# A change to a kernel

A Trainium2 kernel in raw Bass. Each change is traced through the code before it is run; then its result is given, and at the end why.

## The inputs

From the reference program:

~~~python
D_MODEL = 1024
BATCH = 1
SEQ = 512
DEPTH = 1
HEAD_DIM = 64
HEADS_PER_GROUP = 4
DILATION_GROUPS = ((128, 1), (512, 4), (2048, 16))
N_GROUPS = len(DILATION_GROUPS)
N_ATTN_HEADS = N_GROUPS * HEADS_PER_GROUP
ATTN_WIDTH = N_ATTN_HEADS * HEAD_DIM
ATTN_OUT_WIDTH = HEADS_PER_GROUP * HEAD_DIM
QUERY_BLOCK = 128
CONV_WIDTH = D_MODEL // 2
CONV_KERNEL = 31
N_BRANCHES = 2
SPLIT_POINTS = (ATTN_WIDTH, 2 * ATTN_WIDTH, 3 * ATTN_WIDTH, 3 * ATTN_WIDTH + 2 * CONV_WIDTH)
IN_COLS = 3 * ATTN_WIDTH + 2 * CONV_WIDTH + N_BRANCHES * D_MODEL
N_BUCKETS = 32
MAX_DISTANCE = 2048
N_EXPERTS = 16
N_EXPERT_GROUPS = 4
EXPERTS_PER_GROUP = N_EXPERTS // N_EXPERT_GROUPS
TOP_K = 2
D_FF_EXPERT = D_MODEL
MOE_BLOCK = 128
ALPHA = (2 * DEPTH) ** 0.25
BETA = (8 * DEPTH) ** -0.25
LN_EPS = 1e-5
kernel_name = "hybrid_dilated_attn_conformer_grouped_moe_deepnorm"
_drawn_inputs = setup_inputs
def setup_inputs(seed: int = 0) -> dict:
    key = jax.random.key(seed)
    ks = jax.random.split(key, 18)
    f32 = jnp.float32
    def nrm(k, shape, fan_in, scale=1.0):
        return jax.random.normal(k, shape, f32) * (scale * fan_in ** -0.5)
    def gain(k, shape):
        return 1.0 + 0.02 * jax.random.normal(k, shape, f32)
    def small(k, shape):
        return 0.02 * jax.random.normal(k, shape, f32)
    x = jax.random.normal(ks[0], (BATCH, SEQ, D_MODEL), f32)
    w_in = nrm(ks[1], (DEPTH, D_MODEL, IN_COLS), D_MODEL)
    w_in = w_in.at[..., 2 * ATTN_WIDTH:3 * ATTN_WIDTH].multiply(BETA)
    return {
        "x": x,
        "w_in": w_in,
        "w_attn_out": nrm(ks[2], (DEPTH, ATTN_OUT_WIDTH, D_MODEL), ATTN_OUT_WIDTH),
        "w_conv_out": nrm(ks[3], (DEPTH, CONV_WIDTH, D_MODEL), CONV_WIDTH),
        "w_o": nrm(ks[4], (DEPTH, D_MODEL, D_MODEL), D_MODEL, BETA),
        "conv_w": nrm(ks[5], (DEPTH, CONV_KERNEL, CONV_WIDTH), CONV_KERNEL),
        "conv_b": small(ks[6], (DEPTH, CONV_WIDTH)),
        "conv_ln_g": gain(ks[7], (DEPTH, CONV_WIDTH)),
        "conv_ln_b": small(ks[8], (DEPTH, CONV_WIDTH)),
        "ln_mix_g": gain(ks[9], (DEPTH, D_MODEL)),
        "ln_mix_b": small(ks[10], (DEPTH, D_MODEL)),
        "expert_w_gate_up": nrm(ks[11], (DEPTH, N_EXPERTS, D_MODEL, 2 * D_FF_EXPERT), D_MODEL, BETA),
        "expert_w_down": nrm(ks[12], (DEPTH, N_EXPERTS, D_FF_EXPERT, D_MODEL), D_FF_EXPERT, BETA),
        "ln_ffn_g": gain(ks[13], (DEPTH, D_MODEL)),
        "ln_ffn_b": small(ks[14], (DEPTH, D_MODEL)),
        "router_w": nrm(ks[15], (D_MODEL, N_EXPERTS), D_MODEL),
        "rel_bias": 0.5 * jax.random.normal(ks[16], (N_BUCKETS, N_ATTN_HEADS), f32),
    }
def setup_inputs(seed=0):
    import zlib
    import numpy as np
    out = dict(_drawn_inputs(seed))
    spreads = {}
    factors = {'conv_b': 6.404,
     'conv_ln_g': 25.363,
     'conv_ln_b': 64.631,
     'ln_ffn_g': 20.876,
     'ln_ffn_b': 21.752,
     'rel_bias': 20.761,
     'ln_mix_b': 2.702,
     'w_attn_out': 3.86}
    for name, (base, spread) in spreads.items():
        noise = np.random.default_rng([zlib.crc32(name.encode()), seed]).standard_normal(out[name].shape)
        drawn = base * np.exp(spread * noise) if base else spread * noise
        out[name] = __import__('jax').numpy.asarray(drawn.astype(out[name].dtype))
    for name, factor in factors.items():
        out[name] = (out[name] * factor).astype(out[name].dtype)
    return out
~~~

## The kernel

This version passes the check below. Parts that the changes do not touch are left out, as marked.

~~~python
from contextlib import ExitStack
import math
import numpy as np
import concourse.bass as bass
from concourse import mybir
F32 = mybir.dt.float32
F32R = mybir.dt.float32r
I32 = mybir.dt.int32
ALU = mybir.AluOpType
ACT = mybir.ActivationFunctionType
AX = mybir.AxisListType
P = 128
D = 1024
S = 512
NT = S // P
KT = D // P
HD = 64
# ... lines 18 to 20 left out
GW = HPG * HD
# ... lines 22 to 24 left out
TAPS = 31
NBUCKET = 32
MAXDIST = 2048
NE = 16
EG = 4
FF = D
ALPHA = 2.0 ** 0.25
# ... lines 32 to 34 left out
CH = 2048
CC = CH // KT
RM, HM = 3, 2
RE = 16
GU, DN = 8, 4
TAB = 32
MAXOV = TAB - 1 - NE
HALF = P // 2
# ... lines 43 to 79 stand in the diff
    for half in range(2):
        out += [("in", u0 + half * CC), ("in", u0 + CW + half * CC)]
# ... lines 82 to 90 left out
NM = len(CHUNKS)
# ... lines 92 to 116 left out
    plan, at = {}, 0
# ... lines 118 to 129 left out
def build(nc, x, w_in, w_attn_out, w_conv_out, w_o, conv_w, conv_b, conv_ln_g, conv_ln_b,
# ... lines 131 to 133 left out
    with ctx:
        base = (nc.sbuf_base + 63) // 64 * 64
        KB = 1024
        def at(name, shape, dt, kb):
            return nc.alloc_sbuf_tensor_at(name, shape, dt, offset=base + int(kb * KB)).ap()
        def sem(name):
            return ctx.enter_context(nc.semaphore(name))
# ... lines 141 to 147 left out
        x1 = at("x1", [P, NT, D], F32, 88)
# ... lines 149 to 158 left out
        xt = at("xt", [P, NT, D], F32, 144)
# ... lines 160 to 168 left out
        csil = at("csil", [P, 2, S], F32, 128)
        RAW_KB = (184.5, 160, 168.5, 176.5, 152, 40, 48, 32, 56, 72, 64, 80, 0, 8, 16, 24)
        raw_e = [at(f"raw_e{s}", [P, CH], F32, RAW_KB[s]) for s in range(RE)]
        xe = [at(f"xe{s}", [P, D], F32, (104, 108)[s]) for s in range(2)]
# ... lines 173 to 188 stand in the diff
        small = [194.5]
        def tiny(name, shape, dt=F32):
            n = int(np.prod(shape[1:])) * 4
            t = at(name, shape, dt, small[0])
            small[0] += (n + 31) // 32 * 32 / KB
            return t
        ident = tiny("ident", [P, P])
# ... lines 196 to 226 left out
        gb = tiny("gb", [P, 2, KT])
# ... lines 228 to 235 left out
        rows = tiny("rows", [P, NT, 2, 2], I32)
        etf = tiny("etf", [P, TAB + 1])
        eti = tiny("eti", [P, TAB + 1], I32)
        idf = tiny("idf", [P, 2])
        idz = tiny("idz", [P, 2])
        gidx = tiny("gidx", [P, 1], I32)
        sidx = tiny("sidx", [P, 1], I32)
        empty = tiny("empty", [P, 2 * TAB], I32)
        slots = tiny("slots", [P, 2 * TAB], I32)
        rwg = tiny("rwg", [P, KT, NE])
        lsT = at("lsT", [HPG, NG, S], F32, 112)
        lsR = at("lsR", [STACK, NG, S], F32R, 104)
        pairs_r = at("pairs_r", [STACK, 2, P], F32R, 110)
        mxT = at("mxT", [HPG, S], F32, 118)
        assert base + small[0] * KB <= nc.sbuf_usable_end, small
# ... lines 251 to 257 stand in the diff
        raw_in_m = [sem(f"raw_in_m{s}") for s in range(RM)]
        SHARED = {5: 1, 6: 2, 7: 0}
        raw_in = [raw_in_m[SHARED[s]] if s in SHARED else sem(f"raw_in{s}") for s in range(RE)]
        M_USES = [len(range(SHARED[s], NM, RM)) if s in SHARED else 0 for s in range(RE)]
        front_in, front_hi, front_lo = sem("front_in"), sem("front_hi"), sem("front_lo")
        hi_ready, lo_ready = sem("hi_ready"), sem("lo_ready")
        chunk_used = sem("chunk_used")
# ... lines 265 to 277 left out
        att_t, pt_evac, att_o, o_evac = sem("att_t"), sem("pt_evac"), sem("att_o"), sem("o_evac")
        ln_den, lse_ready, lse_T, mixv, mix_exp, mix_F, mixc, aT_sum, aT_hi, aT_ready = (
            sem(n) for n in ("ln_den", "lse_ready", "lse_T", "mixv", "mix_exp", "mix_F", "mixc", "aT_sum", "aT_hi",
                             "aT_ready"))
        cT_done, cstat, cnorm, cb_T, c_silu, c_hi, c_ready = (
# ... lines 283 to 290 stand in the diff
        ln1_scaled, ln1_gain = sem("ln1_scaled"), sem("ln1_gain")
        rwv, rw_sum, nmr_ready = sem("rwv"), sem("rw_sum"), sem("nmr_ready")
        row_T, row_sb, x1n_out = (sem(n) for n in ("row_T", "row_sb", "x1n_out"))
        fin_w, fin_0, fin_last = sem("fin_w"), sem("fin_0"), sem("fin_last")
        pool_set, lnf_in = sem("pool_set"), sem("lnf_in")
        idv, sel_blk, idx_mm = (sem(n) for n in ("idv", "sel_blk", "idx_mm"))
        xe_in = [sem(f"xe_in{s}") for s in range(2)]
        xe_late, second, xe_T, xt_ready = (sem(n) for n in ("xe_late", "second", "xe_T", "xt_ready"))
        silu_done, he_ready, he_T, hT_ready = (sem(n) for n in ("silu_done", "he_ready", "he_T", "hT_ready"))
        yc_ready, ye_ready, y_late, ye_free = (sem(n) for n in ("yc_ready", "ye_ready", "y_late", "ye_free"))
# ... lines 301 to 304 left out
        fin_s, fin_a, fv, fin_ready, lgv, crstd, lrstd, frstd, csd, lsd, fsd = (
            sem(n) for n in ("fin_s", "fin_a", "fv", "fin_ready", "lgv", "crstd", "lrstd", "frstd", "csd", "lsd", "fsd"))
        out_st = sem("out_st")
        win_v = w_in.rearrange("a (k p) c -> p (a k) c", p=P)
        wco_v = w_conv_out.rearrange("a (k p) c -> p (a k) c", p=P)
# ... lines 310 to 319 stand in the diff
            kind, c = CHUNKS[n]
# ... lines 321 to 329 left out
        def in_tiles(tile, n):
# ... lines 331 to 338 stand in the diff
            def fetch(slot, src):
                dst = raw_e[slot]
# ... lines 341 to 352 stand in the diff
            sp.dma_start(ident, c_square[0]).then_inc(sq_in, 16)
            for t in range(NT):
                sp.dma_start(xt[:, t], x_v[:, t]).then_inc(token_in[t], 16)
            for n in range(NM):
# ... lines 357 to 368 left out
                dst, src = in_tiles(raw_m[n % RM], n), mixer_source(n)
                if n == 0:
                    sp.dma_start(dst[:, 0:FRONT], src[:, 0:FRONT]).then_inc(front_in, 16)
                    dst, src = dst[:, FRONT:], src[:, FRONT:]
# ... lines 373 to 379 left out
            sp.wait_ge(wo_used, 3)
            for slot in (8, 9):
                fetch(slot, early[slot])
            sp.wait_ge(wo_done, NT)
# ... lines 384 to 412 stand in the diff
            sp.wait_ge(y_out[0], FIXED // 2 * 16)
            sp.wait_ge(y_out[1], FIXED // 2 * 16)
            sp.wait_ge(y_late, (nblk - FIXED + 1) * 16)
            sp.wait_ge(second, 32)
# ... lines 417 to 426 left out
        def _(pool):
# ... lines 428 to 467 left out
            def fetch_rows(dst, index, table, done):
                pool.indirect_dma_start(dst, None, table, bass.IndirectOffsetOnAxis(index, 0),
                                        bounds_check=S - 1, oob_is_err=False).then_inc(done, 16)
            def store_rows(index, src, done):
                pool.indirect_dma_start(yd, bass.IndirectOffsetOnAxis(index, 0), src, None,
                                        bounds_check=2 * S - 1, oob_is_err=False).then_inc(done, 16)
            def gather(i):
# ... lines 475 to 483 stand in the diff
                store_rows(slots[0:n, 2 * i + 1:2 * i + 2], ye[i % 2][0:n], y_out[i % 2])
                if i == WIDE:
                    store_rows(slots[0:HALF, 2 * SECOND + 1:2 * SECOND + 2], ye2, second)
# ... lines 487 to 489 left out
            fetch_rows(xe[1], gidx, x1n, xe_in[1])
            pool.wait_ge(slots_clear, 16)
            pool.wait_ge(dest_ready, 1)
            for t in range(NT):
# ... lines 494 to 506 stand in the diff
                scatter(i - 1)
            scatter(FIXED - 2)
            pool.wait_ge(tables, 1)
            nblk = pool.value_load(eti[0:1, TAB:TAB + 1], min_val=0, max_val=MAXOV) + NE
# ... lines 511 to 521 left out
            with pool.Fori(FIXED, nblk) as i:
                pool.wait_ge(xe_T, i)
                pool.sem_inc(steps_begun, 1)
# ... lines 525 to 531 stand in the diff
            pool.wait_ge(residual, 1)
# ... lines 533 to 541 left out
        def _(pe):
# ... lines 543 to 814 left out
            for t in range(NT - 1):
                rest = NT - 1 - t
                mm = pe.matmul(ps[:, 1, (t + 1) * NE:NT * NE].rearrange("p (t e) -> p t e", e=NE), ones,
                               sel[:, t].unsqueeze(1).to_broadcast([P, rest, NE]), start=False, stop=(rest == 1),
                               skip_group_check=True)
# ... lines 820 to 823 left out
            n0 = slots_of(0)
            def pick_rows(pair):
# ... lines 826 to 830 left out
                for k in (2 * pair, 2 * pair + 1):
                    for t in range(NT):
                        mm = pe.matmul(ps[:, 6 + pair % 2, k % 2 * P:k % 2 * P + n0], x1[:, t, k * P:(k + 1) * P],
                                       pe_sel[:, 0, t, 0:n0], start=(t == 0), stop=(t == NT - 1))
                mm.then_inc(row_T, 1)
            def lookup():
                pe.wait_ge(sel_blk, 2)
# ... lines 838 to 909 stand in the diff
                pick_rows(0)
                pick_rows(1)
                lookup()
                for c in range(GU):
                    if c == 1:
                        pick_rows(2)
# ... lines 916 to 973 stand in the diff
                act.wait_ge(raw_in_m[n % RM], 16 * (n // RM + 1))
# ... lines 975 to 1125 left out
            act.activation(warm, cst[:, 36:37], ACT.Exp)
            act.wait_ge(rv, NT + 2)
# ... lines 1128 to 1204 stand in the diff
                    act.wait_ge(token_in[t + 1], 32)
                    act.activation(yt[t + 1][:, 0], yt[t + 1][:, 0], ACT.Copy, scale=gwt[:, 0, t + 1:t + 2]
# ... lines 1207 to 1213 left out
        def _(dve):
# ... lines 1215 to 1467 left out
            def gate_weights():
                link(dve.tensor_tensor(c4[:, 6], c4[:, 4], c4[:, 5], ALU.add))
                link(dve.reciprocal(c4[:, 6], c4[:, 6]))
                link(dve.tensor_tensor(gwt, c4[:, 4:6], c4[:, 6:7].to_broadcast([P, 2, NT]), ALU.mult))
# ... lines 1472 to 1520 left out
            def block_table():
                at_ = iota[:, 0:TAB].unsqueeze(2).to_broadcast([P, TAB, NE])
# ... lines 1523 to 1532 left out
            def select(i):
                for t in range(NT):
                    ins = dve.tensor_scalar(pe_sel[:, i, t], iota, rank[:, t, i:i + 1], sel[:, t, i:i + 1],
                                            ALU.is_equal, ALU.mult)
                ins.then_inc(sel_blk, 1)
            def indices():
# ... lines 1539 to 1544 left out
                dve.wait_ge(idv, 3)
# ... lines 1546 to 1590 stand in the diff
            indices()
# ... lines 1592 to 1624 stand in the diff
                dve.wait_ge(token_in[t], 32)
                if t == 0:
                    dve.scalar_tensor_tensor(o, yt[t][:, 0], gwt[:, 0, t:t + 1], x1[:, t], ALU.mult, ALU.add
# ... lines 1628 to 1650 left out
    for place, at in enumerate(BY_PLACE):
# ... lines 1652 to 1682 left out
def kernel(**inputs):
# ... lines 1684 to 1689 left out
    for name, a in [(n, inputs[n]) for n in _INS] + [("c_square", sq), ("c_bucket", tb), ("ln_mix_columns", columns)]:
        a = np.ascontiguousarray(a)
        arrays[f"in_{name}"] = a
        args.append(nc.dram_tensor(f"in_{name}", a.shape, mybir.dt.from_np(a.dtype), kind="ExternalInput").ap())
    args.append(nc.dram_tensor("out_0", (1, S, D), F32, kind="ExternalOutput").ap())
# ... lines 1695 to 1697 left out
~~~

## The check

Each version is built for the chip and then run in the instruction-level simulator with its race detector on. The run must end, and the outputs must be finite and agree with the reference within bounds. A version can fail by a data race, a semaphore race, a deadlock, NaN or inf, wrong values, a read of memory that it has not written, or a refusal by the build. The simulator fills memory that was never written with NaN and refuses most reads of bytes that still belong to an earlier tile. The race detector takes semaphore waits and drains, with what follows from them, as order. Queue order serves between TensorE's matmuls and transposes, except in the row-tile case below; on another engine it does not order a compute instruction's write after an earlier compute instruction's read, whatever the distance. It also counts as data races, when nothing orders them, two engines on one PSUM bank and 32-partition quadrant, reads included; two matmuls from different row tiles of one tiling mode into one bank and quadrant; and two Pool instructions in which different Q7 cores both read or both write the same 16 partitions, the cores being counted from each operand's start partition. A wait on an engine's compute instruction covers its earlier compute instructions. Most reads of SBUF or PSUM bytes last written under another tensor's name are refused, padding included.

## Change 1, to the kernel above

~~~diff
--- before.py
+++ after.py
@@ -43,37 +43,41 @@
 STRIP = 32
 STACK = 32 + HPG
 FRONT = KT // 2
-WIDE = 10
-FULL = 6
-PARTS = ((0, 3), (0, 3), (0, 2), (0, 3), (0, 2), (0, 1), (1, 0), (0, 3),
-         (0, 3), (0, 1), (1, 2), (0, 1), (0, 3), (0, 3), (0, 2), (0, 2))
-BY_PLACE = (0, 1, WIDE, FULL, 3, 7, 8, 12, 13, 2, 4, 14, 15, 5, 9, 11)
+SHARE = (2, 3, 1, 1, 1, 4, 2, 6, 1, 3, 3, 3, 2, 3, 3, 2)
+WIDE = 7
+BY_PLACE = (0, 1, WIDE, 5, 9, 10, 11, 13, 14, 6, 12, 15, 2, 3, 4, 8)
 FIXED = NE - 1
 SECOND = TAB - 1
 SKIP = 8 * S
-def block_parts(i):
-    return PARTS[i] if isinstance(i, int) else PARTS[FIXED]
+STEPS = [(i, half) for i in range(FIXED) for half in ((None,) if SHARE[i] <= 3 else (0, 1))]
+EXTRA = len(STEPS) - FIXED
+def strips_of(i):
+    return SHARE[i] if isinstance(i, int) else SHARE[FIXED]
 def slots_of(i):
-    full, strips = block_parts(i)
-    return P * full + STRIP * strips
+    return STRIP * strips_of(i)
+def banks_of(j):
+    if not isinstance(j, int):
+        return SHARE[FIXED]
+    i, half = STEPS[j]
+    return SHARE[i] if half is None else SHARE[i] // 2
+def gate_bank(j):
+    return 0 if isinstance(j, int) and j == 0 else 3
+def gates(half):
+    return GU if half is None else GU // 2
+def downs(half):
+    return DN if half is None else DN // 2
 def chunk_places():
-    gate, down, at = {}, {}, 0
-    for i in range(FIXED):
-        gate[i], at = at, at + GU
-        if i > 0 and i - 1 not in down:
-            down[i - 1], at = at, at + DN
-        if i == WIDE - 1:
-            down[i], at = at, at + DN
+    gate, down, at = [], [], 0
+    for j, (i, half) in enumerate(STEPS):
+        gate.append(at)
+        at += gates(half)
+        if j > 0:
+            down.append(at)
+            at += downs(STEPS[j - 1][1])
     return gate, down, at
 GATE_AT, DOWN_AT, STATIC = chunk_places()
-def gate_place(i):
-    return GATE_AT[i] if isinstance(i, int) and i < FIXED else i * 12 + (STATIC - 12 * FIXED)
-def down_place(i):
-    return DOWN_AT[i] if isinstance(i, int) and i in DOWN_AT else i * 12 + (STATIC - 12 * FIXED + 12 + GU)
-def down_bank(i):
-    if not isinstance(i, int):
-        return 3
-    return 2 if i == WIDE else 4 if FULL - 2 <= i <= FULL else 3
+SPLIT = {GATE_AT[j] + c for j, (_, half) in enumerate(STEPS) if half is not None for c in range(gates(half))}
+LATE = STATIC - 12 * FIXED
 def mixer_chunks():
     q0, k0, v0, u0, g0 = 0, AW, 2 * AW, 3 * AW, 3 * AW + 2 * CW
     out = []
@@ -173,16 +177,13 @@
         xe2 = at("xe2", [HALF, D], F32, 112)
         ye2 = at("ye2", [HALF, D], F32, 112)
         ye = [at(f"ye{s}", [P, D], F32, (116, 120)[s]) for s in range(2)]
-        xt_full = at("xt_full", [P, KT, P], F32, 124)
         pe_sel = at("pe_sel", [P, 2, NT, P], F32, 128)
-        he_full = at("he_full", [P, FF], F32, 128)
         wide = at("wide", [P, TAB, NE], F32, 132)
         wide2 = at("wide2", [P, TAB, NE], F32, 134)
         x1T = [at("x1T0", [P, D], F32, 128), at("x1T1", [P, D], F32, 132)]
-        hT_full = at("hT_full", [P, KT, P], F32, 132)
         strip = at("strip", [P, 3, 512], F32, 136)
         hT = at("hT", [P, 3, 4, 2, STRIP], F32, 142)
-        xt_strip = [at(f"xt_strip{s}", [P, KT, 3 * STRIP], F32, (145, 148)[s]) for s in range(2)]
+        xt_strip = [at(f"xt_strip{s}", [P, KT * (3, 6)[s] * STRIP], F32, (145, 124)[s]) for s in range(2)]
         yt = [at(f"yt{t}", [P, 2, D], F32, (0, 8, 16, 24)[t]) for t in range(NT)]
         ot = [at(f"ot{t}", [P, D], F32, 32 + 4 * t) for t in range(NT)]
         lnf = at("lnf", [P, 2, D], F32, RAW_KB[6])
@@ -251,7 +252,6 @@
         ps = ctx.enter_context(nc.psum_tensor("ps", [P, 8, S], F32)).ap()
         grow = nc.dram_tensor("grow", [HPG, NG, GTW], F32).ap()
         gtab = nc.dram_tensor("gtab", [NG * HPG, P, GTW], F32).ap()
-        x1d = nc.dram_tensor("x1d", [S, D], F32).ap()
         x1n = nc.dram_tensor("x1n", [S, D], F32).ap()
         yd = nc.dram_tensor("yd", [2 * S, D], F32).ap()
         slotd = nc.dram_tensor("slotd", [P * TAB, 2], I32).ap()
@@ -283,8 +283,8 @@
             sem(n) for n in ("cT_done", "cstat", "cnorm", "cb_T", "c_silu", "c_hi", "c_ready"))
         sig1, sig0 = sem("sig1"), sem("sig0")
         mcv, mga, merged_sum, m_hi, m_ready = (sem(n) for n in ("mcv", "mga", "merged_sum", "m_hi", "m_ready"))
-        xr_in, wo_done, wo_used, lnv, x1_ready, x1_out = (
-            sem(n) for n in ("xr_in", "wo_done", "wo_used", "lnv", "x1_ready", "x1_out"))
+        xr_in, wo_done, wo_used, lnv, x1_ready = (
+            sem(n) for n in ("xr_in", "wo_done", "wo_used", "lnv", "x1_ready"))
         x1_T, x1T_sb, logits, rv, r_exp, sel_ready, rank_mm, tables = (
             sem(n) for n in ("x1_T", "x1T_sb", "logits", "rv", "r_exp", "sel_ready", "rank_mm", "tables"))
         newton, residual = sem("newton"), sem("residual")
@@ -310,10 +310,10 @@
         wao_v = w_attn_out.rearrange("a (k p) c -> p (a k) c", p=P)
         wo_v = w_o.rearrange("a (k p) c -> p (a k) c", p=P)
         wgu_v = expert_w_gate_up.rearrange("a e (k p) c -> (a e) k p c", p=P)
+        wgh_v = expert_w_gate_up.rearrange("a e (j k p) (t h c) -> (a e) h j p k t c", p=P, k=2, t=2, h=2)
         wdn_v = expert_w_down.rearrange("a e (c k p) n -> (a e) c p k n", p=P, k=2)
         x_v = x.rearrange("b (t p) d -> p (b t) d", p=P)
         out_v = out.rearrange("b (t p) d -> (b t) p d", p=P)
-        x1d_v = x1d.rearrange("(t p) d -> t p d", p=P)
         x1n_v = x1n.rearrange("(t p) d -> t p d", p=P)
         yd_v = yd.rearrange("(t p k) d -> t p k d", p=P, k=2)
         def mixer_source(n):
@@ -331,8 +331,15 @@
             kind, _ = CHUNKS[n]
             k = {"in": KT, "vpair": 4, "conv": CT, "attn": 2, "o": 2}[kind]
             return tile.rearrange("p (k c) -> p k c", k=k)
+        def rows_of(i):
+            n = slots_of(i)
+            flat = xt_strip[i % 2] if isinstance(i, int) else xt_strip[1]
+            return flat[:, 0:KT * n].rearrange("p (k c) -> p k c", c=n)
+        def wide_rows(i, g, o):
+            tile = ye[i % 2] if g < 4 else ye2
+            return tile[g % 4 * STRIP:(g % 4 + 1) * STRIP, o * 256:(o + 1) * 256]
         def landed(p):
-            return 16 * (M_USES[p % RE] + p // RE + 1)
+            return 16 * (M_USES[p % RE] + p // RE + 1 + sum(q in SPLIT for q in range(p % RE, p + 1, RE)))
         block = ctx.enter_context(nc.Block())
         @block.sync
         def _(sp):
@@ -341,12 +348,25 @@
                 if len(src.shape) == 3:
                     dst = dst.rearrange("p (k c) -> p k c", k=2)
                 sp.dma_start(dst, src).then_inc(raw_in[slot], 16)
-            def expert(v, e):
-                return v[e] if isinstance(e, int) else v[bass.ds(e, 1)].rearrange(
-                    "a c p n -> (a c) p n" if len(v.shape) == 4 else "a c p k n -> (a c) p k n")
+            def fetch_half(slot, src):
+                dst = raw_e[slot].rearrange("p (k t c) -> p k t c", k=2, t=2)
+                for k in range(2):
+                    sp.dma_start(dst[:, k], src[:, k]).then_inc(raw_in[slot], 16)
+            def gate_source(e, half, c):
+                if isinstance(e, int):
+                    return wgu_v[e, c] if half is None else wgh_v[e, half, c]
+                if half is None:
+                    return wgu_v[bass.ds(e, 1)].rearrange("a c p n -> (a c) p n")[c]
+                return wgh_v[bass.ds(e, 1)].rearrange("a h j p k t c -> (a h) j p k t c")[half][c]
+            def down_source(e, c):
+                return wdn_v[e, c] if isinstance(e, int) else wdn_v[bass.ds(e, 1)].rearrange(
+                    "a c p k n -> (a c) p k n")[c]
             def load(p, src):
                 sp.wait_ge(chunk_used, p - RE + 1)
-                fetch(p % RE, src)
+                if p in SPLIT:
+                    fetch_half(p % RE, src)
+                else:
+                    fetch(p % RE, src)
             def load_late(p, slot, src):
                 sp.wait_ge(chunk_used, p - 11)
                 fetch(slot, src)
@@ -384,29 +404,29 @@
             for slot in range(10, RE):
                 fetch(slot, early[slot])
             for c in range(DN):
-                load(down_place(0) + c, wdn_v[0, c])
+                load(DOWN_AT[0] + c, down_source(0, c))
             sp.wait_ge(tables, 1)
             ids = [0, 1]
-            for i in range(2, FIXED):
-                ids.append(sp.value_load(eti[0:1, i:i + 1], min_val=0, max_val=NE - 1))
-                for c in range(GU):
-                    load(gate_place(i) + c, expert(wgu_v, ids[i])[c])
-                for j in range(max(i - 1, 1), i + 1 if i == WIDE - 1 else i):
-                    if j == WIDE - 1 and i == WIDE:
-                        continue
-                    for c in range(DN):
-                        load(down_place(j) + c, expert(wdn_v, ids[j])[c])
+            for j in range(2, len(STEPS)):
+                i, half = STEPS[j]
+                if i == len(ids):
+                    ids.append(sp.value_load(eti[0:1, i:i + 1], min_val=0, max_val=NE - 1))
+                for c in range(gates(half)):
+                    load(GATE_AT[j] + c, gate_source(ids[i], half, c))
+                before, part = STEPS[j - 1]
+                for c in range(downs(part)):
+                    load(DOWN_AT[j - 1] + c, down_source(ids[before], DN // 2 * (part or 0) + c))
             nblk = sp.value_load(eti[0:1, TAB:TAB + 1], min_val=0, max_val=MAXOV) + NE
             with sp.Fori(FIXED, nblk) as i:
                 cur = sp.value_load(eti[0:1, bass.ds(i, 1)], min_val=0, max_val=NE - 1)
                 prev = sp.value_load(eti[0:1, bass.ds(i - 1, 1)], min_val=0, max_val=NE - 1)
                 for c in range(GU):
-                    load_late(gate_place(i) + c, c, expert(wgu_v, cur)[c])
+                    load_late(i * 12 + LATE + c, c, gate_source(cur, None, c))
                 for c in range(DN):
-                    load_late(gate_place(i) + GU + c, GU + c, expert(wdn_v, prev)[c])
+                    load_late(i * 12 + LATE + GU + c, GU + c, down_source(prev, c))
             final = sp.value_load(eti[0:1, bass.ds(nblk - 1, 1)], min_val=0, max_val=NE - 1)
             for c in range(DN):
-                load_late(nblk * 12 - 4 + c, c, expert(wdn_v, final)[c])
+                load_late(nblk * 12 - 4 + c, c, down_source(final, c))
             sp.wait_ge(chunk_used, nblk * 12 - 9)
             for j, v in enumerate((ln_ffn_g, ln_ffn_b)):
                 sp.dma_start(lnf[:, j], bass.AP(v.tensor, 0, [[0, P], [1, D]])).then_inc(lnf_in, 16)
@@ -475,9 +495,9 @@
                 n = min(slots_of(i), P)
                 if i >= 3:
                     pool.wait_ge(xe_T, i - 2)
-                fetch_rows(xe[i % 2][0:n], slots[0:n, 2 * i:2 * i + 1], x1d, xe_in[i % 2])
+                fetch_rows(xe[i % 2][0:n], slots[0:n, 2 * i:2 * i + 1], x1n, xe_in[i % 2])
                 if i == WIDE:
-                    fetch_rows(xe2, slots[0:HALF, 2 * SECOND:2 * SECOND + 1], x1d, second)
+                    fetch_rows(xe2, slots[0:HALF, 2 * SECOND:2 * SECOND + 1], x1n, second)
             def scatter(i):
                 n = min(slots_of(i), P)
                 pool.wait_ge(ye_ready, i + 1)
@@ -494,13 +514,9 @@
                 for k in range(2):
                     pool.indirect_dma_start(slotd, bass.IndirectOffsetOnAxis(dsti[:, k, t:t + 1], 0), rows[:, t, k], None,
                                             bounds_check=P * TAB - 1, oob_is_err=False).then_inc(slots_out, 16)
-            for t in range(NT):
-                pool.wait_ge(x1_ready, t + 1)
-                pool.dma_start(x1d_v[t], x1[:, t]).then_inc(x1_out, 16)
             pool.wait_ge(slots_out, 16 * 2 * NT)
             pool.dma_start(slots, slotd.rearrange("(s i) c -> s (i c)", s=P)).then_inc(slots_in, 16)
             pool.wait_ge(slots_in, 16)
-            pool.wait_ge(x1_out, 16 * NT)
             gather(2)
             for i in range(1, FIXED - 1):
                 gather(i + 2)
@@ -525,7 +541,7 @@
                 pool.tensor_copy(gidx[0:HALF], slots[0:HALF, bass.ds(2 * i + 2, 1)]).then_inc(pidx, 1)
                 pool.wait_ge(pidx, (i - FIXED) * 2 + 1)
                 pool.sem_inc(steps_begun, 1)
-                fetch_rows(xe[1][0:HALF], gidx[0:HALF], x1d, xe_late)
+                fetch_rows(xe[1][0:HALF], gidx[0:HALF], x1n, xe_late)
                 pool.sem_inc(steps_begun, 1)
                 store_last(i - 1, (i - FIXED) * 2 + 2)
             store_last(nblk - 1, (nblk - FIXED) * 2 + 1)
@@ -838,72 +854,71 @@
                 for t in range(NT):
                     mm = pe.matmul(ps[:, 4, 0:2], pe_sel[:, 1, t], vt[:, t], start=(t == 0), stop=(t == NT - 1))
                 mm.then_inc(idx_mm, 1)
-            def transpose_rows(i):
-                full, strips = block_parts(i)
-                n = STRIP * strips
-                if not (isinstance(i, int) and i == 1):
-                    pe.wait_ge(hT_ready, i - 1)
+            def transpose_rows(i, done):
+                n = min(slots_of(i), P)
+                if not (isinstance(done, int) and done == 0):
+                    pe.wait_ge(hT_ready, done)
                 if isinstance(i, int):
                     pe.wait_ge(xe_in[i % 2], (i + 1) // 2 * 16)
                 else:
                     pe.wait_ge(xe_late, (i - FIXED) * 16)
                     pe.sem_inc(steps_begun, 1)
                 src = xe[i % 2] if isinstance(i, int) else xe[1]
-                if full:
+                for k in range(KT):
+                    mm = pe.transpose(ps[:, 6 + k // 4, k % 4 * n:(k % 4 + 1) * n], src[0:n, k * P:(k + 1) * P],
+                                      ident[0:n, 0:n])
+                if isinstance(i, int) and i == WIDE:
+                    pe.wait_ge(second, 16)
                     for k in range(KT):
-                        mm = pe.transpose(ps[:, 6 + k // 4, k % 4 * P:(k % 4 + 1) * P], src[:, k * P:(k + 1) * P], ident)
-                if strips:
-                    if full:
-                        pe.wait_ge(second, 16)
-                        src = xe2
-                    for k in range(KT):
-                        dst = ps[:, 2, k * n:(k + 1) * n] if full else ps[:, 6 + k // 4, k % 4 * n:(k % 4 + 1) * n]
-                        mm = pe.transpose(dst, src[0:n, k * P:(k + 1) * P], ident[0:n, 0:n])
+                        mm = pe.transpose(ps[:, 5, k * HALF:(k + 1) * HALF], xe2[:, k * P:(k + 1) * P],
+                                          ident[0:HALF, 0:HALF])
                 mm.then_inc(xe_T, 1)
-            def gate_chunk(i, c, w, xt):
-                full, strips = block_parts(i)
-                if full:
-                    for s in range(4):
-                        mm = pe.matmul(ps[:, s], xt_full[:, c], w[:, s * 512:(s + 1) * 512],
-                                       start=(c == 0), stop=(c == GU - 1))
-                for g in range(strips):
+            def gate_chunk(i, c, w, xt, bank):
+                for g in range(strips_of(i)):
                     for s in range(4):
                         at_ = slice(s * STRIP, (s + 1) * STRIP)
-                        mm = pe.matmul(ps[at_, 4 * full + g], xt[:, c, g * STRIP:(g + 1) * STRIP],
+                        mm = pe.matmul(ps[at_, bank + g], xt[:, c, g * STRIP:(g + 1) * STRIP],
                                        w[:, s * 512:(s + 1) * 512], start=(c == 0), stop=(c == GU - 1))
                 mm.then_inc(chunk_used, 1)
+            def half_gate_chunk(i, c, w, xt, bank):
+                for k in (2 * c, 2 * c + 1):
+                    for g in range(strips_of(i)):
+                        for s in range(4):
+                            at_ = slice(s * STRIP, (s + 1) * STRIP)
+                            col = k % 2 * D + s * 256
+                            mm = pe.matmul(ps[at_, bank + g // 2, g % 2 * 256:(g % 2 + 1) * 256],
+                                           xt[:, k, g * STRIP:(g + 1) * STRIP], w[:, col:col + 256],
+                                           start=(k == 0 and g % 2 == 0), stop=(k == KT - 1), skip_group_check=True)
+                mm.then_inc(chunk_used, 1)
             def down_chunk(i, c, w):
-                full, strips = block_parts(i)
-                bank = down_bank(i)
-                if full:
-                    for k in range(2):
-                        for o in range(2):
-                            mm = pe.matmul(ps[:, bank + o], hT_full[:, 2 * c + k],
-                                           w[:, k * D + o * 512:k * D + (o + 1) * 512],
-                                           start=(c + k == 0), stop=(c == DN - 1 and k == 1))
-                for g in range(strips):
+                for g in range(strips_of(i)):
                     for k in range(2):
                         for o in range(2):
                             at_ = slice((2 * k + o) * STRIP, (2 * k + o + 1) * STRIP)
                             kk = 2 * c + k
-                            mm = pe.matmul(ps[at_, bank + 2 * full + g], hT[:, g, kk % 4, kk // 4],
+                            mm = pe.matmul(ps[at_, g], hT[:, g, kk % 4, kk // 4],
                                            w[:, k * D + o * 512:k * D + (o + 1) * 512],
                                            start=(c == 0), stop=(c == DN - 1))
                 mm.then_inc(chunk_used, 1)
-            def transpose_hidden(i):
-                full, strips = block_parts(i)
-                pe.wait_ge(he_ready, i + 1)
-                pe.wait_ge(xt_ready, i + 1)
-                if not isinstance(i, int):
+            def half_down_chunk(i, half, c, w):
+                for k in (2 * c, 2 * c + 1):
+                    for g in range(strips_of(i)):
+                        for s in range(4):
+                            at_ = slice(s * STRIP, (s + 1) * STRIP)
+                            col = k % 2 * D + s * 256
+                            mm = pe.matmul(ps[at_, g // 2, g % 2 * 256:(g % 2 + 1) * 256],
+                                           hT[:, g // 2, g % 2 * 2 + k % 2, k // 2], w[:, col:col + 256],
+                                           start=(half == 0 and k == 0 and g % 2 == 0), stop=(half == 1 and k == 3),
+                                           skip_group_check=True)
+                mm.then_inc(chunk_used, 1)
+            def transpose_hidden(j, rows):
+                pe.wait_ge(he_ready, j + 1)
+                pe.wait_ge(xt_ready, rows)
+                if not isinstance(j, int):
                     pe.sem_inc(steps_begun, 1)
-                if full:
-                    for k in range(KT):
-                        mm = pe.transpose(ps[:, 6 + k // 4, k % 4 * P:(k % 4 + 1) * P],
-                                          he_full[:, k * P:(k + 1) * P], ident)
-                for g in range(strips):
+                for g in range(banks_of(j)):
                     for b in range(4):
-                        bank = 5 if full else 6 + g // 2
-                        mm = pe.transpose(ps[:, bank, (g % 2 * 4 + b) * HALF:(g % 2 * 4 + b + 1) * HALF],
+                        mm = pe.transpose(ps[:, 6 + g // 2, (g % 2 * 4 + b) * HALF:(g % 2 * 4 + b + 1) * HALF],
                                           strip[HALF:P, g, b * P:(b + 1) * P], ident[HALF:P, HALF:P])
                 mm.then_inc(he_T, 1)
             def first_block():
@@ -916,58 +931,64 @@
                         pick_rows(3)
                     pe.wait_ge(row_sb, c // 2 + 1)
                     pe.wait_ge(raw_in[c], landed(c))
-                    gate_chunk(0, c, raw_e[c], xt_strip[0])
+                    gate_chunk(0, c, raw_e[c], rows_of(0), gate_bank(0))
                     if c == GU - 3:
                         pe.wait_ge(row_sb, KT // 2)
-                        transpose_rows(1)
-            def gate_up(i):
+                        transpose_rows(1, 0)
+            def gate_up(j):
+                i, half = STEPS[j]
                 pe.wait_ge(xt_ready, i)
-                pe.wait_ge(he_ready, i)
-                if i == WIDE or i == WIDE + 2:
-                    pe.wait_ge(ye_ready, i if i == WIDE else i - 1)
-                for c in range(GU):
-                    p = gate_place(i) + c
+                if j > 1:
+                    pe.wait_ge(he_ready, j)
+                for c in range(gates(half)):
+                    p = GATE_AT[j] + c
                     pe.wait_ge(raw_in[p % RE], landed(p))
-                    gate_chunk(i, c, raw_e[p % RE], xt_strip[i % 2])
-                transpose_rows(i + 1)
-            def down(i):
-                pe.wait_ge(hT_ready, i + 1)
-                if i > 0:
+                    if half is None:
+                        gate_chunk(i, c, raw_e[p % RE], rows_of(i), gate_bank(j))
+                    else:
+                        half_gate_chunk(i, c, raw_e[p % RE], rows_of(i), gate_bank(j))
+                if half != 0:
+                    transpose_rows(i + 1, j)
+            def down(j):
+                i, half = STEPS[j]
+                pe.wait_ge(hT_ready, j + 1)
+                if i > 0 and half != 1:
                     pe.wait_ge(ye_ready, i)
-                for c in range(DN):
-                    p = down_place(i) + c
+                for c in range(downs(half)):
+                    p = DOWN_AT[j] + c
                     pe.wait_ge(raw_in[p % RE], landed(p))
-                    down_chunk(i, c, raw_e[p % RE])
-            USES = STATIC // RE
+                    if half is None:
+                        down_chunk(i, c, raw_e[p % RE])
+                    else:
+                        half_down_chunk(i, half, c, raw_e[p % RE])
+            USES = [M_USES[s] + STATIC // RE + sum(q in SPLIT for q in range(s, STATIC, RE)) for s in range(RE)]
             def late_gate_up(i):
                 pe.wait_ge(xt_ready, i)
-                pe.wait_ge(he_ready, i)
+                pe.wait_ge(he_ready, i + EXTRA)
                 for c in range(GU):
-                    pe.wait_ge(raw_in[c], (i - FIXED + USES + M_USES[c] + 1) * 16)
-                    gate_chunk(i, c, raw_e[c], xt_strip[1])
-                transpose_rows(i + 1)
+                    pe.wait_ge(raw_in[c], (i - FIXED + USES[c] + 1) * 16)
+                    gate_chunk(i, c, raw_e[c], rows_of(i), gate_bank(i))
+                transpose_rows(i + 1, i + EXTRA)
             def late_down(i, first, nth):
-                pe.wait_ge(hT_ready, i + 1)
+                pe.wait_ge(hT_ready, i + EXTRA + 1)
                 pe.wait_ge(ye_ready, i)
                 for c in range(DN):
-                    pe.wait_ge(raw_in[first + c], (nth + M_USES[first + c]) * 16)
+                    pe.wait_ge(raw_in[first + c], (nth + USES[first + c]) * 16)
                     down_chunk(i, c, raw_e[first + c])
             first_block()
-            transpose_hidden(0)
-            for i in range(1, FIXED):
-                gate_up(i)
-                if i != WIDE:
-                    down(i - 1)
-                transpose_hidden(i)
-                if i == WIDE - 1:
-                    down(i)
+            transpose_hidden(0, 1)
+            for j in range(1, len(STEPS)):
+                i, half = STEPS[j]
+                gate_up(j)
+                down(j - 1)
+                transpose_hidden(j, i if half == 0 else i + 1)
             pe.wait_ge(tables, 1)
             nblk = pe.value_load(eti[0:1, TAB:TAB + 1], min_val=0, max_val=MAXOV) + NE
             with pe.Fori(FIXED, nblk) as i:
                 late_gate_up(i)
-                late_down(i - 1, GU, i - FIXED + USES + 1)
-                transpose_hidden(i)
-            late_down(nblk - 1, 0, nblk - FIXED + USES + 1)
+                late_down(i - 1, GU, i - FIXED + 1)
+                transpose_hidden(i + EXTRA, i + 1)
+            late_down(nblk - 1, 0, nblk - FIXED + 1)
         @block.scalar
         def _(act):
             def cut(n):
@@ -1128,77 +1149,65 @@
             act.activation(pr, pr, ACT.Exp).then_inc(r_exp, 1)
             standardise(NT - 2)
             standardise(NT - 1)
-            def two_banks(bank, parts=slice(0, P)):
-                return ps[parts, bank:bank + 2].rearrange("p a c -> p (a c)")
-            def silu(i):
-                full, strips = block_parts(i)
-                act.wait_ge(chunk_used, gate_place(i) + GU)
-                if not (isinstance(i, int) and i == 0):
-                    act.wait_ge(he_T, i)
-                if full:
-                    ins = act.activation(he_full, two_banks(0), ACT.Silu)
-                if strips:
-                    ins = act.activation(strip[HALF:P, 0:strips], ps[0:HALF, 4 * full:4 * full + strips], ACT.Silu)
-                ins.then_inc(silu_done, 1)
+            def silu(j, used):
+                act.wait_ge(chunk_used, used)
+                if not (isinstance(j, int) and j == 0):
+                    act.wait_ge(he_T, j)
+                n, bank = banks_of(j), gate_bank(j)
+                act.activation(strip[HALF:P, 0:n], ps[0:HALF, bank:bank + n], ACT.Silu).then_inc(silu_done, 1)
             def rows(i):
-                full, strips = block_parts(i)
-                n = STRIP * strips
                 act.wait_ge(xe_T, i)
-                if full:
-                    ins = act.activation(xt_full, two_banks(6).rearrange("p (k c) -> p k c", c=P), ACT.Copy)
-                if strips:
-                    dst = (xt_strip[i % 2] if isinstance(i, int) else xt_strip[1])[:, :, 0:n]
-                    src = ps[:, 2, 0:KT * n] if full else ps[:, 6:8, 0:4 * n]
-                    if full:
-                        ins = act.activation(dst, src.rearrange("p (k c) -> p k c", c=n), ACT.Copy)
-                    else:
-                        ins = act.activation(dst.rearrange("p (a k) c -> p a k c", a=2),
-                                             src.rearrange("p a (k c) -> p a k c", c=n), ACT.Copy)
+                n = min(slots_of(i), P)
+                dst = rows_of(i)
+                for k in range(KT):
+                    ins = act.activation(dst[:, k, 0:n], ps[:, 6 + k // 4, k % 4 * n:(k % 4 + 1) * n], ACT.Identity,
+                                         scale=gb[:, 0, k:k + 1], bias=gb[:, 1, k:k + 1])
+                if isinstance(i, int) and i == WIDE:
+                    for k in range(KT):
+                        ins = act.activation(dst[:, k, P:P + HALF], ps[:, 5, k * HALF:(k + 1) * HALF], ACT.Identity,
+                                             scale=gb[:, 0, k:k + 1], bias=gb[:, 1, k:k + 1])
                 ins.then_inc(xt_ready, 1)
             def output(i, used):
-                full, strips = block_parts(i)
-                bank = down_bank(i)
+                n = strips_of(i)
                 act.wait_ge(chunk_used, used)
                 if not (isinstance(i, int) and i == 0):
                     act.wait_ge(ye_ready, i)
-                if full:
+                if n <= 3:
+                    ins = act.activation(strip[0:HALF, 0:n], ps[HALF:P, 0:n], ACT.Copy)
+                else:
                     act.wait_ge(y_out[i % 2], i // 2 * 16)
-                    ins = act.activation(ye[i % 2][:, 0:512], ps[:, bank], ACT.Copy)
-                if strips:
-                    first = bank + 2 * full
-                    ins = act.activation(strip[0:HALF, 0:strips], ps[HALF:P, first:first + strips], ACT.Copy)
+                    for g in range(n):
+                        for o in range(2):
+                            ins = act.activation(wide_rows(i, g, o),
+                                                 ps[o * STRIP:(o + 1) * STRIP, g // 2, g % 2 * 256:(g % 2 + 1) * 256],
+                                                 ACT.Copy)
                 ins.then_inc(yc_ready, 1)
-            n0, n1 = slots_of(0), slots_of(1)
+            n0 = slots_of(0)
             def picked(pair):
                 act.wait_ge(row_T, pair + 1)
                 for k in (2 * pair, 2 * pair + 1):
-                    ins = act.activation(xt_strip[0][:, k], ps[:, 6 + pair % 2, k % 2 * P:k % 2 * P + n0], ACT.Identity,
+                    ins = act.activation(rows_of(0)[:, k], ps[:, 6 + pair % 2, k % 2 * P:k % 2 * P + n0], ACT.Identity,
                                          scale=gb[:, 0, k:k + 1], bias=gb[:, 1, k:k + 1])
                 ins.then_inc(row_sb, 1)
-            def fetched():
-                act.wait_ge(xe_T, 1)
-                for k in range(KT):
-                    ins = act.activation(xt_strip[1][:, k], ps[:, 6 + k // 4, k % 4 * n1:(k % 4 + 1) * n1], ACT.Identity,
-                                         scale=gb[:, 0, k:k + 1], bias=gb[:, 1, k:k + 1])
-                ins.then_inc(xt_ready, 1)
             for pair in range(KT // 2):
                 picked(pair)
             act.activation(warm, cst[:, 36:37], ACT.Silu)
-            fetched()
-            silu(0)
-            for i in range(1, FIXED):
-                silu(i)
-                rows(i + 1)
-                if i != WIDE:
-                    output(i - 1, down_place(i - 1) + DN)
-                if i == WIDE - 1:
-                    output(i, down_place(i) + DN)
+            rows(1)
+            silu(0, GU)
+            for j in range(1, len(STEPS)):
+                i, half = STEPS[j]
+                silu(j, GATE_AT[j] + gates(half))
+                if half != 0:
+                    rows(i + 1)
+                before, part = STEPS[j - 1]
+                if part != 0:
+                    output(before, DOWN_AT[j - 1] + downs(part))
             act.wait_ge(tables, 1)
             nblk = act.value_load(eti[0:1, TAB:TAB + 1], min_val=0, max_val=MAXOV) + NE
             with act.Fori(FIXED, nblk) as i:
-                silu(i)
+                silu(i + EXTRA, i * 12 + LATE + GU)
                 rows(i + 1)
-                output(i - 1, gate_place(i) + GU + DN)
+                output(i - 1, i * 12 + LATE + GU + DN)
             output(nblk - 1, nblk * 12)
             for t in range(NT):
                 if t + 1 < NT:
@@ -1546,45 +1555,42 @@
                 dve.tensor_copy(gidx, idf[:, 0:1]).then_inc(idv, 1)
             def two_banks(bank, parts=slice(0, P)):
                 return ps[parts, bank:bank + 2].rearrange("p a c -> p (a c)")
-            def multiply(i):
-                full, strips = block_parts(i)
-                dve.wait_ge(silu_done, i + 1)
-                if full:
-                    ins = dve.tensor_tensor(he_full, he_full, two_banks(2), ALU.mult)
-                if strips:
-                    gate = strip[HALF:P, 0:strips]
-                    ins = dve.tensor_tensor(gate, gate, ps[HALF:P, 4 * full:4 * full + strips], ALU.mult)
-                ins.then_inc(he_ready, 1)
-            def hidden(i):
-                full, strips = block_parts(i)
-                dve.wait_ge(he_T, i + 1)
-                if full:
-                    ins = dve.tensor_copy(hT_full.rearrange("p k c -> p (k c)"), two_banks(6))
-                if strips:
-                    src = ps[:, 5, 0:strips * 256] if full else two_banks(6)[:, 0:strips * 256]
-                    ins = dve.tensor_copy(hT[:, 0:strips].rearrange("p g b h c -> p (g b h c)"), src)
-                ins.then_inc(hT_ready, 1)
+            def multiply(j):
+                n, bank = banks_of(j), gate_bank(j)
+                dve.wait_ge(silu_done, j + 1)
+                gate = strip[HALF:P, 0:n]
+                dve.tensor_tensor(gate, gate, ps[HALF:P, bank:bank + n], ALU.mult).then_inc(he_ready, 1)
+            def hidden(j):
+                n = banks_of(j)
+                dve.wait_ge(he_T, j + 1)
+                dve.tensor_copy(hT[:, 0:n].rearrange("p g b h c -> p (g b h c)"), two_banks(6)[:, 0:n * 256]
+                                ).then_inc(hT_ready, 1)
             def output(i):
-                full, strips = block_parts(i)
-                first = down_bank(i) + 2 * full
-                dst = ye2 if full else ye[0] if not isinstance(i, int) else ye[i % 2]
+                n = strips_of(i)
+                dst = ye[i % 2] if isinstance(i, int) else ye[0]
                 dve.wait_ge(yc_ready, i + 1)
                 if not isinstance(i, int):
                     dve.wait_ge(ye_free, i - FIXED + 2)
                 elif i >= 2:
                     dve.wait_ge(y_out[i % 2], i // 2 * 16)
-                if full:
-                    ins = dve.tensor_copy(ye[i % 2][:, 512:D], ps[:, first - 1])
-                for g in range(strips):
-                    for o in range(2):
-                        at_ = slice(o * STRIP, (o + 1) * STRIP)
-                        ins = dve.tensor_tensor(dst[g * STRIP:(g + 1) * STRIP, o * 512:(o + 1) * 512],
-                                                ps[at_, first + g], strip[at_, g], ALU.add)
+                if n <= 3:
+                    for g in range(n):
+                        for o in range(2):
+                            at_ = slice(o * STRIP, (o + 1) * STRIP)
+                            ins = dve.tensor_tensor(dst[g * STRIP:(g + 1) * STRIP, o * 512:(o + 1) * 512],
+                                                    ps[at_, g], strip[at_, g], ALU.add)
+                else:
+                    for g in range(n):
+                        for o in range(2, 4):
+                            ins = dve.tensor_copy(wide_rows(i, g, o),
+                                                  ps[o * STRIP:(o + 1) * STRIP, g // 2, g % 2 * 256:(g % 2 + 1) * 256])
                 ins.then_inc(ye_ready, 1)
             def gain_shift(t):
                 dve.tensor_tensor(x1[:, t], x1[:, t], lnm[:, 0], ALU.mult).then_inc(ln1_gain, 1)
                 dve.wait_ge(ln1_gain, t + 1)
                 dve.tensor_tensor(x1[:, t], x1[:, t], lnm[:, 1], ALU.add).then_inc(x1_ready, 1)
+                dve.wait_ge(x1_ready, t + 1)
+                dve.tensor_scalar(x1[:, t], x1[:, t], ALPHA, None, ALU.mult).then_inc(residual, 1)
             select(0)
             select(1)
             counts()
@@ -1592,33 +1598,28 @@
             order_experts()
             block_table()
             slot_addresses()
+            gate_weights()
+            multiply(0)
+            hidden(0)
             dve.wait_ge(ln_in, 32)
             dve.wait_ge(row_T, KT // 2)
             dve.wait_ge(x1n_out, 16 * NT)
-            gain_shift(0)
-            gain_shift(1)
-            multiply(0)
-            gain_shift(2)
-            gain_shift(3)
-            gate_weights()
-            hidden(0)
-            for i in range(1, FIXED):
-                multiply(i)
-                if i != WIDE:
-                    output(i - 1)
-                hidden(i)
-                if i == WIDE - 1:
-                    output(i)
+            for t in range(NT):
+                gain_shift(t)
+            for j in range(1, len(STEPS)):
+                multiply(j)
+                before, part = STEPS[j - 1]
+                if part != 0:
+                    output(before)
+                hidden(j)
             dve.wait_ge(tables, 1)
             nblk = dve.value_load(eti[0:1, TAB:TAB + 1], min_val=0, max_val=MAXOV) + NE
             with dve.Fori(FIXED, nblk) as i:
-                multiply(i)
+                multiply(i + EXTRA)
                 output(i - 1)
-                hidden(i)
+                hidden(i + EXTRA)
             output(nblk - 1)
-            dve.wait_ge(x1_out, 16 * NT)
-            dve.tensor_scalar(x1, x1, ALPHA, None, ALU.mult).then_inc(residual, 1)
-            dve.wait_ge(residual, 1)
+            dve.wait_ge(residual, NT)
             dve.wait_ge(lnf_in, 32)
             for t in range(NT):
                 o = ot[t]
~~~

### Trace

1. The diff, in order.
 - Constants: `SHARE`, `WIDE=7`, `STEPS`, `SPLIT`, `LATE`, `gate_bank`, new chunk places.
 - SBUF: `xt_full`, `he_full`, `hT_full` go; `xt_strip` becomes flat, at 145 and 124 KB.
 - `x1d` and `x1_out` go; gathers read `x1n`.
 - `rows_of`, `wide_rows`, `landed` with `SPLIT`; SP loads in halves.
 - PE: split gate and down chunks, transposes.
 - ACT: `silu`, `rows`, `output`. DVE: `multiply`, `hidden`, `output`, and `gain_shift` with ALPHA.

2. Steps. `SHARE` has values above 3 at i=5 (4) and i=7 (6). `STEPS` therefore has 17 entries: j=0..4 are i=0..4, j=5,6 are i=5, j=7 is i=6, j=8,9 are i=7, j=10..16 are i=8..14. EXTRA=2.
 Gate chunks: 13·8+4·4=120. Downs cover j=0..15: whole steps among these are 12·4=48, and halves 4·2=8, so 56. STATIC=176=11·16. LATE=176-180=-4. At i=15, i·12+LATE=176, as needed, and `nblk*12-4` is the end of the loop, matching `load_late(nblk * 12 - 4 + c)`. After the final down, chunk_used is nblk·12, matching `output(nblk - 1, nblk * 12)`.

3. Places. gate 0:0, gate 1:8, down 0:16, gate 2:20, down 1:28, gate 3:32, down 2:40, gate 4:44, down 3:52, gate 5:56 (4), down 4:60 (4), gate 6:64 (4), down 5:68 (2), gate 7:70 (8), down 6:78 (2), gate 8:80 (4), down 7:84 (4), gate 9:88 (4), down 8:92 (2), gate 10:94. SP loops gate j, then down j-1, in the same order, starting at j=2 after down 0. The PE order is gate_up(j), down(j-1). Agrees.

4. Slot counts. A SPLIT load makes two DMAs of 16. `landed(p)` adds one per SPLIT place up to p in that slot, and successive `load` calls into a slot are serialised by `chunk_used`. For slots 5..7, shared with `raw_in_m`, M_USES covers the mixer uses. `USES[s]` is M_USES+11+splits, and the late gate at i=15 waits for USES+1. `late_down(i-1, GU, 1)` waits for (1+USES)·16 in slots 8..11. `late_down(nblk-1, 0, nblk-FIXED+1)` waits for one more than the loop's uses. `load_late` waits `p - 11`: the ring is 12, so the first, p=176, waits for 165. Slot 0 last held p=160; used count 161 is needed. Slot 11 gets p=187 and waits for 176. It closes.

5. Half sources. `wgh_v` splits rows as (j k p), k=2, j=4, and columns as (t h c), c=512. For half h the tile is [P, k, t, c]: 2·2·512=2048. `src[:, k]` is p,t,c, a three-dimensional DMA, with 512-float runs. `half_gate_chunk` reads `col = k % 2 * D + s * 256`: s=0,1 is t=0 (gate), s=2,3 is t=1 (up). So partitions 0..63 carry gate and 64..127 up. `silu` reads 0..63 and `multiply` 64..127. Register form: `wgh_v[ds(e,1)]` has dims a h j p k t c; merging (a h) is regular and `[half][c]` is static. Good.

6. Is the hidden layout right? For half h, FF index is h·512+s·256+u, s=0,1. After multiply, `strip[64+32s+r, g//2, g%2*256+u]`. `transpose_hidden` handles b of 128 columns: dst columns (s·32+r). So `hT[:, G, b, s, r]` with b = (g%2)·2+u//128. Down reads `hT[:, g//2, g%2*2 + k%2, k//2]`, k=0..3: s=k//2, u//128=k%2, giving FF h·512+k·128. `down_source(.., DN//2*part + c)` has FF rows (2·part+c)·256+k·128, which is part·512+(2c+k%2)·128. They match. Down output partition s·32 is output column block s·256, and `wide_rows` writes o·256. ACT takes o=0,1 and DVE 2,3.

7. Accumulation bits in the half forms. Two groups share one bank: `start=(k == 0 and g % 2 == 0)`. At k=0, g=0 each of the four quadrants is cleared; g=1 overwrites clear columns. The Trainium skill's PSUM page states that clearing is per bank and written quadrant and that a clear bit gives an overwrite, so this is the first idiom. The second down half has start false everywhere and continues in banks 0..2. Between them, gate of the second half uses `gate_bank`=3..5, and for WIDE `banks_of`=3: banks 3,4,5. Block 5: 3,4. Neither touches 0..2.

8. WIDE's row transposes use bank 5 for `xe2`. `transpose_rows(7)` is called in gate_up(7) (i=6, SHARE 2, banks 3,4). Bank 5's earlier user: i=3..6 gates use up to 3+`banks_of`-1: 3..3, 3..3, 3..4, 3..4. No live data. ACT reads bank 5 in `rows(7)`, and PE next writes it in gate 8, after `xt_ready >= 7`. Bank 6,7: `transpose_rows(i+1, j)` waits hT_ready j, so DVE's read of the former hidden transpose is done. `transpose_hidden(j, rows)` waits `xt_ready` i+1, or i for a first half. For j=9 it waits 8, after rows(8), closed. For j=8, bank 6,7 rows(7) read was waited at 7.

9. Does `gate_up` overwrite bank 3.. while DVE reads? It waits `he_ready >= j` for j>1; j=1 writes bank 3 after gate 0 in banks 0,1. Down 0 writes banks 0,1 after `hT_ready >= 1`, hence after multiply(0). Did bank 3 or 4 have readers before gate 1? `lookup` writes bank 4 and DVE `indices()` reads it; i=1 has SHARE 3, so gate 1 writes banks 3,4,5. PE waits `xt_ready >= 1` in gate_up(1): ACT after `xe_T` 1, after `xe_in[1]`, after the gather by `gidx`, which `indices()` writes. That orders bank 4. Bank 5 before: earlier users lie in omitted router code, and `idx_mm` comes after it. First block now uses banks 0,1, as before.

10. Down of j after output of the previous block: `ye_ready >= i`, except second halves. `output` of wide block: ACT and DVE read banks 0..2 in one bank and quadrant? ACT reads quadrants 0,1, DVE 2,3, and DVE waits `yc_ready`. PE down(j) for the next block waits `ye_ready`, which covers both, since DVE waited on ACT. `yc_ready` for the next block by ACT waits `ye_ready >= i`.

11. SBUF of `xt_strip[1]`: KT·192·4=6144 B, 124..130 KB. It overlaps `pe_sel` (128..), `x1T0` (128). `xt_strip[0]`: 3072 B at 145..148; `xt[:, 0]` at 144. Odd blocks use 124: WIDE is 7, odd, 192 columns, reaching 130; others with 96 columns reach 127. Block 5, 128 columns: 4096 B, to 128. Only WIDE reaches 128..130, long after `pe_sel`. But does the build refuse the aliasing? Aliases are by offset throughout. `ye` at 116 and 120 ends at 124; `csil` at 128 is old. What held 124..128 before rows(1)? Previously `xt_full` there, written at a FULL step, and rows(1)'s destination stood at 148..151. Now ACT writes 124..127 in `rows(1)`, after `xe_T` 1, which follows all gate 0 chunks but two and the whole mixer. Layout around 124 in the mixer is omitted; mixer readers on PE precede that increment.

12. Who reads `wide` and `wide2` (132..136) or `strip` at 136..142, `hT` at 142..145: unchanged. `multiply(0)` is now before the gain work, after `slot_addresses`, and `strip` is unmoved.

13. `gate_chunk` operands: moving `w` 512, stationary 32 columns. The 6-strip slice is contiguous in `rows_of`. `rows` for WIDE fills columns 0..127 and 128..191. Block 5 has n=128. Transposes at 128: 4·128=512 per bank. `wide_rows`: g<4 in `ye[1]`, g=4,5 in `ye2` rows 0..63. `ye2` aliases `xe2` at 112: ACT writes after down 9, PE's `xe2` reads ended at `xe_T` 7. The `second` store follows at i==WIDE, with `ye_ready` 8.

14. ACT writes `ye2` and DVE writes it with different columns. DVE waits `yc_ready`. ACT guards `ye[1]` by `y_out[1] >= 3*16`: blocks 1,3,5 stored, i//2=3. For block 5: 2. Right. Both halves of `second`: 16 then 32. Fine.

15. Gathers now read `x1n`; `pool.wait_ge(x1_out…)` goes. Are `x1n` stores complete before them? `fetch_rows(xe[1], gidx, x1n, xe_in[1])` already reads `x1n` on Pool before these; its wait is in the omitted lines just above. Pool's earlier wait holds for later issues. Unselected slots, index beyond bounds, leave old `xe` data, as before; `xe2` fresh bytes at 112 were written under other names. If slots at `xe2` are skipped and nothing fills it first, PE reads bytes of another tensor. The same gather existed with HALF rows and `empty` table; a fill or initialisation is in omitted Pool lines. For `xe[0]`, the first user now is block 2, 32 rows (SHARE[2]=1), then block 4 with 32 rows, i=6 with 64, i=8 with 32, i=10 with 96. Formerly block 2 fetched 64 rows. Any clear of `xe` lies omitted; whether empties occur needs that.

16. Do the shares fit this input's counts? BY_PLACE orders the experts by size in steps. Sum of SHARE is 2+3+1+1+1+4+2+6+1+3+3+3+2+3+3+2=40 strips, 1280 slots for 1024 pairs. Old capacities by place: place 0 96, 1 96, 2 64, 3 96, 4 64, 5 32, 6 128, 7 96, 8 96, 9 32, 10 192, 11 32, 12 96, 13 96, 14 64, 15 64. With BY_PLACE mapping place to size order, old rank capacities: positions in old BY_PLACE (0,1,10,6,3,7,8,12,13,2,4,14,15,5,9,11): 96,96,192,128,96,96,96,96,96,64,64,64,64,32,32,32. New list (0,1,7,5,9,10,11,13,14,6,12,15,2,3,4,8): 64,96,192,128,96,96,96,96,96,64,64,64,32,32,32,32. Rank 0 falls to 64 and rank 12 to 32. `block_table` and the overflow steps from FIXED handle excess blocks, and `slots_of` may feed omitted capacity constants (`for place, at in enumerate(BY_PLACE)`). The first entries are experts 0 and 1 themselves, as `ids = [0, 1]`; overflow absorbs excess.

17. Pre-scaling x1 by ALPHA in `gain_shift`. Who reads x1? Final adds use it. PE `pick_rows` reads raw x1, guarded by `row_T`, KT//2. Router transposes precede. Pool's x1n store is guarded. DVE is in-place with waits on `x1_ready` t+1 and final `residual` NT. But Pool has `pool.wait_ge(residual, 1)` in the context line. Previously that meant the whole x1 was scaled, after all DVE outputs. `residual` now reaches 1 early, during the first gain_shift. It follows `store_last(nblk - 1, …)` on Pool; the lines after it are left out. They may read `ot`, `yt` rows or x1. If Pool then issues the `yd` loads into `yt`, at 0..32 KB over `raw_e[12..15]`, those slots lie outside the final 0..11 ring, so its order rests on other waits. If Pool instead computes on `x1` for some token, scaling of late t would be unordered by the count 1. `store_last` waits for `ye_ready` of nblk-1 or equivalent, which comes from DVE after all gain_shifts; a wait on an engine's compute instruction covers its earlier compute instructions. So the scaled x1 is covered anyhow.

18. Is the `residual` semaphore race-safe? Increments come from DVE only, in order: `residual` 1 could be met only by the first. `ln1_gain` t+1 is same-engine. Value 1 is unambiguous on one engine.

19. Fori counts: `hidden(i+EXTRA)` waits `he_T >= i+3`. At i=15, j=17: seventeen prior. Pool waits use i-based `xe_T` and `ye_ready`, unchanged. Pool `gather(i)` overwrites `xe` after `xe_T` i-2: consistent with blocks. WIDE's `xe2` gather at gather(7): its 112..116 region holds `lsT` from the attention, long over. `steps_begun` increments: PE per iteration one in transpose_rows, one in transpose_hidden, unchanged.

20. A deadlock check on the wide block: SP gates j=9 at p=88 waits used 73, within gate 7. `transpose_rows(8, 9)` waits hT_ready 9, given by hidden(8); PE's down(8) comes later but hidden(8) needs only he_T 9, done in step 8. ACT order at j=8: silu(8), no rows, output(6); j=9: silu(9), rows(8), no output; j=10: silu, rows(9), output(7). PE down(9) occurs at j=10, after transpose_rows(9). DVE output(7) at j=10, before hidden(10). `transpose_hidden(10)` waits he_ready 11. DVE's multiply(10) precedes. No cycle.

21. Weighing. No fault stands in the printed lines. The riskiest new access is ACT's write of `xt_strip[1]` at 124 KB, closed by `act.wait_ge(xe_T, i)` behind PE's queue. The remaining doubt is in omitted initialisation and rank tables. The forecast is a pass.

Verdict before the run: it passes the check (chance of passing: 73 in 100).

### Result

The version produced NaN or inf.

~~~text
NonfiniteError: yd has 11264 nan elements, 4.296875%
~~~

## Trying a fix

The message counts 11264 = 11 * 1024 elements, or 11 rows of `yd`. The 4.296875% makes the whole 262144 = P * 2 * D, one `yd_v[t]` tile, so 11 pairs of that tile have no written result. Block 14 is gated as step 16 with `SHARE[14]` = 3 strips, but its down pass is `late_down(i - 1, ...)` at i = 15. There `strips_of` gets a register and returns `SHARE[FIXED]` = 2. Both `output(i - 1)` calls do the same, so strip 2, slots 64 to 95, gets no result. `store_last` likely stores only HALF rows. Before, `PARTS[14]` and `PARTS[15]` were both (0, 2); the new `SHARE` set it off. Places 14 and 15 must have equal shares. Exchanging the shares of places 12 and 14 gives that, and `BY_PLACE` is reordered to keep every rank's capacity. Widening the late path instead would outgrow the HALF rows of its gathers.

~~~diff
--- before.py
+++ after.py
@@ -44,7 +44,7 @@
 STACK = 32 + HPG
 FRONT = KT // 2
-SHARE = (2, 3, 1, 1, 1, 4, 2, 6, 1, 3, 3, 3, 2, 3, 3, 2)
+SHARE = (2, 3, 1, 1, 1, 4, 2, 6, 1, 3, 3, 3, 3, 3, 2, 2)
 WIDE = 7
-BY_PLACE = (0, 1, WIDE, 5, 9, 10, 11, 13, 14, 6, 12, 15, 2, 3, 4, 8)
+BY_PLACE = (0, 1, WIDE, 5, 9, 10, 11, 12, 13, 6, 14, 15, 2, 3, 4, 8)
 FIXED = NE - 1
 SECOND = TAB - 1
~~~

Block 14 then has 64 slots in its gather, gate, down and output, as the register path assumes. Capacities by rank stay 64, 96, 192, 128, five of 96, three of 64 and four of 32, totalling 40 strips. `STEPS`, `STATIC` and the chunk ring do not change. Block 12 now fills 96 columns of `xt_strip[0]`, which fits, as block 10 does. What remains is a left-out table that rests on the order, or a second fault in the final additions. Chance of passing: 85 in 100.

The patched version passed the check.

The run confirms that equal shares for places 14 and 15 remove the NaN; the patched version was not run on a chip. It does not show which strip's rows were missing, and the `HALF` rows of `store_last` stay a guess at left-out lines. "Places 14 and 15 must have equal shares" was stricter than the fault: the printed lines drop strips only where block 14 has more than `SHARE[FIXED]`, and a smaller share was not tried. The patch cures the fault and gives up nothing of the change. A `SHARE` of 3 for block 15 would also need wider late gathers, and likely wider stores.

## Why change 1 failed

A block whose down pass and output run in the run-time loop must have no more strips than `strips_of` returns for a register. The rule comes from the code: the static steps take a block's own `SHARE`, and the loop always takes `SHARE[FIXED]`. Before the change the two entries of `PARTS` were alike, so the hand-over lost nothing. A chip would be harmed: those expert outputs are never computed, and old DRAM bytes would be added.

The trace in hindsight. Step 16 listed `SHARE` and the rank capacities, then closed with "overflow absorbs excess". It never asked whether the code that finishes block 14 uses block 14's strip count. Step 4 ran `late_down(i-1, GU, 1)` for semaphore values only, and step 14 checked outputs only at blocks 7 and 5. The first loop trip was the place to look.

Step 9's "First block now uses banks 0,1, as before" is false: `PARTS[0]` was `(0, 3)`, banks 0 to 2. The new use is narrower, so no fault follows. Step 7's "Between them, gate of the second half" is false too: `gate_up(j)` runs before `down(j - 1)`, so the second half's gate precedes the first down half, and the gate between the two down halves is the next block's. That gate also starts at bank 3, so banks 0 to 2 stay untouched. Step 21's "No fault stands in the printed lines" falls with step 16. Step 15's worry about unwritten `xe` rows is not what the message reports.

To carry over. When per-block sizes change and a software pipeline hands its last static block to a run-time loop, run the first trip with i-1 and compare the size the loop assumes with that block's own.
